# A change to a kernel

A Trainium2 kernel in raw Bass. Each change is traced through the code before it is run; then its result is given, and at the end why.

## The inputs

From the reference program:

~~~python
D_MODEL = 1024
BATCH = 1
SEQ = 256
DEPTH = 2
N_MIXERS = 2
N_LAYERS_A = (DEPTH + 1) // 2
N_LAYERS_B = DEPTH // 2
A_HEADS = 4
A_QK_DIM = D_MODEL // (2 * A_HEADS)
A_V_DIM = D_MODEL // A_HEADS
A_CHUNK = 128
A_HQ = A_HEADS * A_QK_DIM
A_HV = A_HEADS * A_V_DIM
A_IN_COLS = 2 * A_HQ + 2 * A_HV + 2 * A_HEADS
B_HEADS = 8
B_HEAD_DIM = D_MODEL // (2 * B_HEADS)
B_V_DIM = 2 * B_HEAD_DIM
B_ROT_DIM = B_HEAD_DIM // 4
ROPE_THETA = 500000.0
Q_BLOCK = 128
B_IN_COLS = 3 * D_MODEL
N_EXPERTS = 16
N_GROUPS = 4
EXPERTS_PER_GROUP = N_EXPERTS // N_GROUPS
TOP_K = 2
D_EXPERT = 512
MOE_BLOCK = 128
EPS = 1e-6
RW_HEADS = 8
RW_HEAD = 64
RW_DIM = RW_HEADS * RW_HEAD
RW_LORA_W = 64
RW_LORA_A = 64
RW_LORA_G = 128
RW_SPLITS = [RW_DIM, 2 * RW_DIM, 3 * RW_DIM, 3 * RW_DIM + RW_LORA_W,
             3 * RW_DIM + RW_LORA_W + RW_LORA_A]
SG_GROUPS = 4
SG_CHUNK = 128
SG_GROUP_DIM = 128
SG_DIM = SG_GROUPS * SG_GROUP_DIM
AB_IN_DIM = AB_SHIFT_DIM + 2 * SG_DIM
MLA_HEADS = 16
def setup_inputs(seed=0):
    out = dict(first_inputs(seed))
    for name, value in second_inputs(seed + 1).items():
        if name != "x":
            out[name + "_2"] = value
    return out
def setup_inputs(seed=0):
    import zlib
    import numpy as np
    out = dict(_drawn_inputs(seed))
    spreads = {}
    factors = {'a_h_norm': 3.146,
     'b_q_norm': 5.425,
     'b_k_norm': 7.773,
     'b_lam_k1': 2.699,
     'b_lam_k2': 3.351,
     'b_o_norm': 3.678,
     'rw_w2_2': 8.0,
     'rw_a0_2': 2.877,
     'rw_k_k_2': 8.0,
     'rw_k_a_2': 4.887,
     'rw_gn_g_2': 8.0,
     'rw_gn_b_2': 7.707,
     'sg_ln_g_2': 8.0,
     'sg_ln_b_2': 8.0,
     'sg_b_2': 2.749,
     'mla_q_norm_2': 8.0,
     'mla_kv_norm_2': 8.0,
     'moe_b_group_2': 8.0,
     'moe_b_expert_2': 8.0}
    for name, (base, spread) in spreads.items():
        noise = np.random.default_rng([zlib.crc32(name.encode()), seed]).standard_normal(out[name].shape)
        drawn = base * np.exp(spread * noise) if base else spread * noise
        out[name] = jnp.asarray(drawn.astype(out[name].dtype))
    for name, factor in factors.items():
        out[name] = (out[name] * factor).astype(out[name].dtype)
    return out
~~~

## The kernel

This version passes the check below. Parts that the changes do not touch are left out, as marked.

~~~python
from contextlib import ExitStack, contextmanager
import math
import numpy as np
import concourse.bass as bass
from concourse import mybir
F32 = mybir.dt.float32
I32 = mybir.dt.int32
ALU = mybir.AluOpType
ACT = mybir.ActivationFunctionType
AX_X = mybir.AxisListType.X
P = 128
D = 1024
KT = D // P
S = 256
# ... lines 15 to 76 left out
    names, at, parts = {}, 0, []
# ... lines 78 to 108 left out
def stage(nc, tag, names):
    names = names.split()
    with ExitStack() as held:
        sems = [held.enter_context(nc.semaphore(f"{tag}_{n}", num=STAGE_SEM0 + i)) for i, n in enumerate(names)]
# ... lines 113 to 115 left out
def linker(eng, sem):
    count = [0]
    def link(ins):
        count[0] += 1
        ins.then_inc(sem, 1)
        eng.wait_ge(sem, count[0])
    return link
def marker(eng, sem):
# ... lines 124 to 128 left out
    def need(mark_no):
        eng.wait_ge(sem, mark_no)
# ... lines 131 to 133 left out
class Chip:
# ... lines 135 to 140 left out
        self.H = sb("H", [P, KT, S])
        self.big = sb("scratch", [P, NBUF * BUF])
        self.B = [self.big[:, i * BUF:(i + 1) * BUF] for i in range(NBUF)]
        self.PS = ctx.enter_context(nc.psum_tensor("PS", [P, 8, BANK], F32))
        self.vec = sb("vec", [P, NVEC])
        self.mod = sb("mod", [P, 96])
# ... lines 147 to 151 left out
        self.ada_ones = sb("ada_ones", [P, 63])
        self.ident = sb("ident", [P, P])
        self.ones = sb("ones", [P, P])
# ... lines 155 to 159 left out
        self.plan = []
        self.used = 0
    def v(self, name, j=0, w=1):
        at, _ = VCOL[name]
        return self.vec[:, at + j:at + j + w]
    def const(self, name):
        at, w = self.cnames[name]
        return self.consts[:, at:at + w]
    def row(self, name, j=0, w=None):
        at, ww = RCOL[name]
        w = ww if w is None else w
        return self.t["rows"][0:1, at + j:at + j + w].to_broadcast([P, w])
    def unit(self, u):
        _, a, b = self.plan[u].shape
        return self.ring[:, u % RING, 0:a * b].rearrange("p (a b) -> p a b", b=b)
    def loaded(self, eng, u):
        eng.wait_ge(self.slot_loaded[u % RING], 16 * (u // RING + 1))
    def freed(self, u):
        return self.slot_free[u % RING]
    def load(self, sp, v):
        if v >= len(self.plan):
            return
        if v >= RING:
            sp.wait_ge(self.slot_free[v % RING], v // RING)
        sp.dma_start(self.unit(v), self.plan[v]).then_inc(self.slot_loaded[v % RING], 16)
    def refill(self, sp, u0, n):
        for u in range(u0, u0 + n):
            self.load(sp, u + RING)
def w_units(w, widths=None):
    k, n = w.shape
    v = w.rearrange("(k p) n -> p k n", p=P)
    out, at = [], 0
    widths = widths or [min(SLOT // (k // P), n)] * (n // min(SLOT // (k // P), n))
    for b in widths:
        out.append(v[:, :, at:at + b])
        at += b
# ... lines 196 to 202 stand in the diff
    for i, (u, _, _, _) in enumerate(tiles):
        if u is not None:
            last_of[u] = i
    with stage(nc, tag, "chain summed evicted late_evicted aside reply landed") as (
            block, chain, summed, evicted, late_evicted, aside, reply, landed):
        @block.sync
        def _(sp):
            for dst, src in loads:
                sp.dma_start(dst, src).then_inc(landed, 16)
            C.refill(sp, u0, units)
            if loads:
                sp.wait_ge(landed, 16 * len(loads))
        def gone(eng, i):
            if i in late:
                eng.wait_ge(late_evicted, sum(j in late for j in range(i + 1)))
            else:
                eng.wait_ge(evicted, sum(j not in late for j in range(i + 1)))
        @block.tensor
        def _(pe):
            seen = -1
            for i, (u, pairs, M, N) in enumerate(tiles):
                if i in tensor_at:
                    tensor_at[i](pe, aside, reply)
# ... lines 226 to 228 left out
                if i >= nb:
                    gone(pe, i - nb)
                if late.get(i) is not None:
                    gone(pe, late[i]) if late[i] >= 0 else pe.wait_ge(aside, -late[i])
                for k, (lhsT, rhs) in enumerate(pairs):
# ... lines 234 to 241 stand in the diff
                    continue
                eng.wait_ge(summed, i + 1)
# ... lines 244 to 249 stand in the diff
                evictions(act)
        else:
            @block.vector
            def _(dve):
                evictions(dve)
        if late or vector:
            @block.vector
            def _(dve):
                link = linker(dve, chain)
                if vector:
                    vector(dve, link, evicted, aside, reply, landed)
                for i in sorted(late):
                    dve.wait_ge(summed, i + 1)
                    late_evict(link, i, C.PS[0:tiles[i][2], i % nb, 0:tiles[i][3]]).then_inc(late_evicted, 1)
                if vector_end:
                    vector_end(dve, link, evicted)
    C.used += units
def cm_tiles(C, u, x, cols=None, m=P, kt=KT, at=0):
    w = C.unit(C.used + u)
    cols = cols or w.shape[2] - at
    return [(u, [(w[:, k, at + j * m:at + (j + 1) * m], x[:, k, :]) for k in range(kt)], m, S)
            for j in range(cols // m)]
def tm_tiles(C, u, x, kt=KT, cols=slice(None)):
    w = C.unit(C.used + u)
    return [(u, [(x[:, k, tt * P:(tt + 1) * P], w[:, k, cols]) for k in range(kt)], P, w[:, 0, cols].free_size())
            for tt in range(TT)]
def norm(C, tag, src, groups, per, mat, n, eps, sq, out, post=None, affine=None, center=None, floor=None,
# ... lines 277 to 286 left out
    with stage(nc, tag, "chain made mean_sum centered squared square_sum logged root scaled landed") as (
# ... lines 288 to 290 left out
        if loads:
            @block.sync
            def _(sp):
                for dst, s in loads:
                    sp.dma_start(dst, s).then_inc(landed, 16)
                sp.wait_ge(landed, 16 * len(loads))
        @block.vector
        def _(dve):
# ... lines 299 to 315 left out
            for b in range(banks):
                dve.wait_ge(root, b + 1)
# ... lines 318 to 325 left out
                for k in range(per):
                    nc.vector.scalar_tensor_tensor(affine[0][:, k, :], x[:, k, :], affine[1][:, k:k + 1], out[:, 0, :],
                                                   ALU.mult, ALU.mult).then_inc(scaled, 1)
        @block.scalar
        def _(act):
            for b in range(banks):
                for i in range(steps):
# ... lines 333 to 337 left out
                    nc.scalar.activation(sq[:, j:j + step, :], x[:, j:j + step, :], ACT.Square).then_inc(squared, 1)
            warm(C, ACT.Sqrt if by_root else ACT.Ln)
            for b in range(banks):
                o, total = out[:, b * gb:b * gb + gb, :], sums[:, b * gb:b * gb + gb, :]
                act.wait_ge(square_sum, b + 1)
# ... lines 343 to 345 left out
            if not by_root:
                for b in range(banks):
                    o = out[:, b * gb:b * gb + gb, :]
                    act.wait_ge(logged, b + 1)
                    nc.scalar.activation(o, o, ACT.Exp, scale=-0.5).then_inc(root, 1)
            if affine is not None:
                dst, _, bias = affine
                for k in range(per):
                    act.wait_ge(scaled, k + 1)
                    nc.scalar.activation(dst[:, k, :], dst[:, k, :], ACT.Identity, bias=bias[:, k:k + 1])
        @block.tensor
        def _(pe):
# ... lines 358 to 366 left out
            for b in range(banks):
                for g in range(b * gb, b * gb + gb):
                    for j in range(per):
                        tile = g * per + j
                        if tile % step == 0:
                            pe.wait_ge(squared, tile // step + 1)
                        last = nc.tensor.matmul(sums[:, g, :], mat, sq[:, tile, :],
                                                start=(j == 0), stop=(j == per - 1))
                last.then_inc(square_sum, 1)
def modulated_norm(C, tag, gain, shift, scale, loads=(), before=None):
# ... lines 377 to 384 left out
def layer_norm(C, tag, src, g, b, loads=(), before=None):
    norm(C, tag, src, 1, KT, C.ones[:, :], D, LN_EPS_COL, C.B[1], C.B[3][:, 0:S].unsqueeze(1),
         affine=(C.X[:, :, :], g, b), center=C.B[2], loads=loads, before=before)
ADA_BANK = 7
def ada_start(C):
    nc = C.nc
    with stage(nc, "ada_start", "silu cleared") as (block, silu, cleared):
        @block.scalar
        def _(act):
            nc.scalar.activation(C.small[:, 8:16], C.v("c", 0, 8), ACT.Silu).then_inc(silu, 1)
        @block.vector
        def _(dve):
            nc.vector.memset(C.ada_ones[:, :], 0.0).then_inc(cleared, 1)
            nc.vector.memset(C.ada_win[:, :, :], 0.0).then_inc(cleared, 1)
            dve.wait_ge(silu, 1)
            dve.wait_ge(cleared, 2)
            nc.vector.memset(C.ada_ones[:, 31:32], 1.0)
            nc.vector.tensor_copy(C.ada_win[:, :, 31:32], C.small[:, 8:16].unsqueeze(2))
def ada_unit(C, pe, at, u, last_u=23):
    C.loaded(pe, at)
    w = C.unit(at)
    for k in range(2):
        for g in range(4):
            last = C.nc.tensor.matmul(C.PS[32 * g:32 * g + 32, ADA_BANK, :], C.ada_win[:, 2 * g + k, 31 - u:63 - u],
                                      w[:, 2 * g + k, :], start=(k == 0 and (u == 0 or u == 12 and g > 0)), stop=(u == last_u and k == 1))
    last.then_inc(C.freed(at), 1)
def ada_fold(C, dve, link, at, acc):
    C.loaded(dve, at)
    w = C.unit(at)
    for k in range(KT):
        c = C.small[:, 8 + k:9 + k]
        last = C.nc.vector.tensor_scalar(acc, w[:, k, :], c, None, ALU.mult) if k == 0 else \
            C.nc.vector.scalar_tensor_tensor(acc, w[:, k, :], c, acc, ALU.mult, ALU.add)
# ... lines 418 to 423 stand in the diff
    rows = C.B[8][:, 512:1024]
    with stage(nc, tag, "chain summed taken turned") as (block, chain, summed, taken, turned):
        if units:
            @block.sync
            def _(sp):
                C.refill(sp, u0, units)
        @block.scalar
        def _(act):
            act.wait_ge(summed, 1)
            nc.scalar.copy(rows, C.PS[:, ADA_BANK, :]).then_inc(taken, 1)
        @block.tensor
        def _(pe):
            for u in range(units):
                ada_unit(C, pe, u0 + u, first + u, first + units - 1)
            nc.tensor.transpose(C.PS[:, 0, 0:P], C.ident[:, :], C.ident[:, :]).then_inc(summed, 1)
            pe.wait_ge(taken, 1)
            for j in range(4):
                last = nc.tensor.transpose(C.PS[:, 1, j * P:(j + 1) * P], rows[:, j * P:(j + 1) * P], C.ident[:, :])
            last.then_inc(turned, 1)
        @block.vector
        def _(dve):
            link = linker(dve, chain)
            dve.wait_ge(turned, 1)
            got = C.PS[:, 1, :].rearrange("p (j g u) -> p u j g", g=4, u=32)[:, first:first + n]
            m = C.mod[:, 4 * first:4 * (first + n)]
            link(nc.vector.tensor_reduce(m.rearrange("p (u j) -> p u j", j=4), got, AX_X, ALU.add))
            nc.vector.tensor_tensor(m, m, C.v("b_ada", 4 * first, 4 * n), ALU.add)
    C.used += units
def add_residual(C, gate):
    def evict(dve, i, ps):
        return C.nc.vector.scalar_tensor_tensor(C.X[:, i, :], ps, gate[:, i:i + 1], C.X[:, i, :], ALU.mult, ALU.add)
    return evict
def add_alpha(C, dst):
    def evict(dve, i, ps):
        return C.nc.vector.scalar_tensor_tensor(dst[:, i, :], C.X[:, i, :], ALPHA, ps, ALU.mult, ALU.add)
    return evict
def attention(C, tag, items, scale, causal, maps, scores, values, combine, buf, mask):
# ... lines 461 to 464 left out
    E = [buf[:, i * W:(i + 1) * W].rearrange("p (m k) -> p m k", m=maps) for i in range(4)]
    at = 4 * W
# ... lines 467 to 471 left out
    first = ((0, 1, 6, 7), (0, 6))[maps - 1]
    ahead = len(first)
    bank = lambda i, w0, w1: C.PS[:, first[i % ahead]:first[i % ahead] + maps, w0:w1]
    with stage(nc, tag, "chain scored limit expd probs transposed probs_T pv_done out") as (
# ... lines 476 to 546 left out
        def _(act):
            warm(C, ACT.Exp)
            for i in range(n + 4):
# ... lines 550 to 564 left out
                if i < n:
# ... lines 566 to 568 left out
                    for m in range(maps):
                        last = nc.scalar.activation(E[i % 4][:, m, 0:nks[i] * P], C.PS[:, first[i % ahead] + m, 0:nks[i] * P],
# ... lines 571 to 575 left out
def mlstm_loads(C):
    t, misc = C.t, C.B[4]
    return [(misc[:, 0:64].rearrange("p (k n) -> p k n", n=8),
             t["a_w_in"].rearrange("(k p) n -> p k n", p=P)[:, :, 3072:3080]),
            (misc[0:4, 64:64 + 512].rearrange("p (h m) -> p h m", h=4),
# ... lines 581 to 586 stand in the diff
    V = C.B[1].rearrange("p (t v) -> p t v", t=TT)
    O = tiles3(C.B[2])
    NUM = tiles3(C.B[3])
# ... lines 590 to 597 left out
    at = [i for i, x in enumerate(ML_UNITS) if x == "w"]
    tiles = cm_tiles(C, at[0], C.H) + cm_tiles(C, at[1], C.H) + tm_tiles(C, at[2], C.H) + tm_tiles(C, at[3], C.H) \
        + cm_tiles(C, at[4], C.H) + cm_tiles(C, at[5], C.H) \
        + [(None, [(wg[:, k, 4 * g:4 * g + 4], C.H[:, k, :]) for k in range(KT)], 4, S) for g in range(2)]
    def evict(act, i, ps):
# ... lines 603 to 612 left out
    fold_at = [C.used + i for i, x in enumerate(ML_UNITS) if x == "a"]
    FOLD = [C.B[7][:, i * 512:(i + 1) * 512] for i in range(2)]
    def fold(dve, link, evicted, aside, reply, landed):
        for n, at in enumerate(fold_at):
            if n >= 2:
                dve.wait_ge(reply, n - 1)
# ... lines 619 to 634 stand in the diff
            link = linker(dve, chain)
            link(nc.vector.memset(ones4, 1.0))
            link(nc.vector.scalar_tensor_tensor(tmp, gf, -1.0, gf, ALU.mult, ALU.max))
            dve.sem_inc(abs_z, 1)
# ... lines 639 to 642 left out
            dve.sem_inc(u_ready, 1)
# ... lines 644 to 648 left out
            dve.sem_inc(u_ready, 1)
        @block.scalar
        def _(act):
            act.wait_ge(abs_z, 1)
            nc.scalar.activation(tmp, tmp, ACT.Exp, scale=-1.0).then_inc(log1p, 1)
            act.wait_ge(log1p, 1)
# ... lines 655 to 667 stand in the diff
            last.then_inc(u_T, 1)
    Dm = [tiles3(C.B[6], 2 * i, 2) for i in range(2)]
    Wm = [tiles3(C.B[6], 4 + 2 * i, 2) for i in range(2)]
    r = C.B[7][:, 0:S]
# ... lines 672 to 680 stand in the diff
                if h >= 2:
                    pe.wait_ge(taken, h - 1)
                nc.tensor.matmul(C.PS[:, h % 2, 0:S], sel[:, h, :], negm, start=True, stop=True)
# ... lines 684 to 686 left out
                                            Q[:, h, :], start=True, stop=True)
                last.then_inc(scored, 1)
            start(0)
# ... lines 690 to 697 stand in the diff
                w = Wm[h % 2]
                for st in range(TT):
                    nc.tensor.matmul(C.PS[:, 4, 0:S], C.ones[:, :], w[:, st, :], start=(st == 0), stop=(st == 1))
# ... lines 701 to 706 left out
        def _(dve):
            link = linker(dve, chain)
# ... lines 709 to 715 left out
            for h in range(4):
# ... lines 717 to 731 left out
                link(nc.vector.tensor_tensor(NUM[:, 2 * h:2 * h + 2, :], C.PS[:, 5:7, 0:S],
                                             r.unsqueeze(1).to_broadcast([P, 2, S]), ALU.mult))
                dve.sem_inc(taken, 1)
        @block.scalar
        def _(act):
# ... lines 737 to 744 stand in the diff
            last = nc.vector.scalar_tensor_tensor(NUM[:, j, :], NUM[:, j, :], C.v("a_h_norm", j), R4[:, j // 2, :],
                                                  ALU.mult, ALU.mult)
# ... lines 747 to 754 stand in the diff
            (m[:, 1536:1792].bitcast(I32), C.t["positions"].to_broadcast([P, S])), (m[:, 1792:2048], C.row("lam"))]
def diff_attention(C):
    nc = C.nc
# ... lines 758 to 760 left out
    m = C.B[9]
    rot, mask, inv = m[:, 0:P], m[:, P:2 * P], m[:, 256:257]
    cos, sin, ang, k = (m[:, 512 + i * S:512 + (i + 1) * S] for i in range(4))
# ... lines 764 to 770 stand in the diff
        if i < 16:
            return nc.scalar.copy(K_[:, i - 8, :], ps)
        a, tt = divmod(i - 16, 2)
# ... lines 774 to 778 left out
    def tables(dve, link, aside):
# ... lines 780 to 792 left out
        dve.sem_inc(aside, 1)
        dve.wait_ge(aside, 2)
        nc.vector.tensor_scalar(lam[:, 4:5], lam[:, 2:3], lam[:, 3:4], LAM_INIT, ALU.subtract, ALU.add)
        nc.vector.tensor_scalar(C.small[:, 24:25], C.v("b_o_norm"), 1.0 - LAM_INIT, None, ALU.mult)
    def sines(act, aside):
        act.wait_ge(aside, 1)
        nc.scalar.activation(sin, ang, ACT.Sin)
        nc.scalar.activation(cos, k, ACT.Sin)
        nc.scalar.activation(lam[:, 2:4], lam[:, 0:2], ACT.Exp).then_inc(aside, 1)
    R8 = tiles3(C.B[6])
    chunks = []
    for n, (X, gain) in enumerate(((Q, C.v("b_q_norm")), (K_, C.v("b_k_norm")))):
        SQ, RT = tiles3(C.B[4 + n]), tiles3(C.B[6 + n])
        chunks += [(X[:, j:j + 2, :], gain, SQ[:, j:j + 2, :], RT[:, j:j + 2, :]) for j in range(0, KT, 2)]
# ... lines 807 to 815 stand in the diff
            act.wait_ge(square_sum, c + 1)
            nc.scalar.activation(chunks[c][3], two(4 + c % 2), ACT.Ln, bias=C.small[:, EPS_COL:EPS_COL + 1],
                                 scale=1.0 / 64).then_inc(logged, 1)
        def inverse_roots(act, cs):
            for c in cs:
                act.wait_ge(logged, c + 1)
                nc.scalar.activation(chunks[c][3], chunks[c][3], ACT.Exp, scale=-0.5).then_inc(root, 1)
        def scalar_part(i):
            def f(act, aside, evicted):
                if i == 2:
                    sines(act, aside)
                if i % 2 == 0 and i <= 16:
                    act.wait_ge(evicted, i)
                    square(i // 2 - 1)
                if i % 2 and 3 <= i:
                    log(act, (i - 3) // 2)
                if i == 10:
                    inverse_roots(act, range(4))
                if i == 17:
                    inverse_roots(act, range(4, 8))
# ... lines 836 to 841 stand in the diff
                    if c >= 2:
                        pe.wait_ge(logged, c - 1)
                    nc.tensor.matmul(two(4 + c % 2), C.ones64[:, :], chunks[c][2], start=True, stop=True).then_inc(square_sum, 1)
                for c in {12: (0,), 13: (1,), 14: (2,), 15: (3,), 18: (4, 5), 19: (6, 7)}.get(i, ()):
                    pe.wait_ge(normed, c + 1)
                    if c >= 2:
                        pe.wait_ge(roped, c - 1)
                    nc.tensor.matmul(two(6 + c % 2), rot, chunks[c][0], start=True, stop=True).then_inc(turned, 1)
# ... lines 850 to 856 stand in the diff
                    nc.vector.scalar_tensor_tensor(x, x, gain, r, ALU.mult, ALU.mult).then_inc(normed, 1)
                    dve.wait_ge(normed, c + 1)
                    nc.vector.tensor_tensor(r, x, wide(cos), ALU.mult).then_inc(scaled, 1)
                for c in cs:
                    x, _, tmp, r = chunks[c]
                    dve.wait_ge(turned, c + 1)
# ... lines 863 to 869 stand in the diff
              lambda h, kb: [(V[:, kb, h * P:(h + 1) * P], P, 0)],
              (lambda h, qb: O[:, h:h + 1, qb * P:(qb + 1) * P], lam[:, 4:5]), C.big[:, 5 * BUF:7 * BUF], mask)
    def post(link, b):
        o = O[:, 2 * b:2 * b + 2, :]
        nc.vector.scalar_tensor_tensor(o, o, C.small[:, 24:25], R8[:, 2 * b:2 * b + 2, :], ALU.mult, ALU.mult)
    norm(C, "da_on", O, 8, 1, C.ones[:, :], P, EPS_COL, C.B[4], R8, post)
    project(C, "da_out", cm_tiles(C, 0, O) + cm_tiles(C, 1, O), 2, add_residual(C, C.mod[:, 64:72]), on="dve")
# ... lines 877 to 880 left out
def mla(C):
# ... lines 882 to 885 left out
    CQ, CKV = tiles3(C.B[5], 0, 2), tiles3(C.B[5], 2, 2)
# ... lines 887 to 892 left out
    tiles = cm_tiles(C, 0, C.X) + cm_tiles(C, 1, C.X, m=96)
    def evict(act, i, ps):
# ... lines 895 to 902 left out
    both = tiles3(C.B[5], 0, 4)
# ... lines 904 to 907 left out
    tiles = cm_tiles(C, 0, CQ, m=96, kt=2)
# ... lines 909 to 923 left out
    def evict(act, i, ps):
# ... lines 925 to 933 left out
    order = sorted(late)
# ... lines 935 to 961 left out
def cross_attention(C, tag, src, gain, bias):
# ... lines 963 to 967 left out
    tiles = cm_tiles(C, 0, M) + cm_tiles(C, 1, M) + tm_tiles(C, 2, M) + tm_tiles(C, 3, M)
    first_q = len(tiles)
    tiles += cm_tiles(C, 4, C.X) + cm_tiles(C, 5, C.X)
    def evict(act, i, ps):
# ... lines 972 to 979 left out
    with ExitStack() as held:
        mean_sum, centered, squared, square_sum, logged, root, scaled, normed = (
# ... lines 982 to 987 left out
        def pe_squares(pe, aside, reply):
            for j in range(KT):
                if j % 2 == 0:
                    pe.wait_ge(squared, j // 2 + 1)
                last = nc.tensor.matmul(squares, C.ones[:, :], sq[:, j, :], start=(j == 0), stop=(j == KT - 1))
            last.then_inc(square_sum, 1)
        def dve_norm(dve, link, evicted, aside, reply, landed):
# ... lines 995 to 999 left out
            dve.wait_ge(root, 1)
            for j in range(KT):
                nc.vector.scalar_tensor_tensor(C.X[:, j, :], cen[:, j, :], gain[:, j:j + 1], r,
                                               ALU.mult, ALU.mult).then_inc(scaled, 1)
        def act_squares(act, aside, evicted):
            for j in range(0, KT, 2):
                act.wait_ge(centered, j // 2 + 1)
                nc.scalar.activation(sq[:, j:j + 2, :], cen[:, j:j + 2, :], ACT.Square).then_inc(squared, 1)
        def act_root(act, aside, evicted):
            act.wait_ge(square_sum, 1)
            nc.scalar.activation(r, squares, ACT.Ln, bias=C.small[:, LN_EPS_COL:LN_EPS_COL + 1], scale=1.0 / D).then_inc(logged, 1)
            act.wait_ge(logged, 1)
            nc.scalar.activation(r, r, ACT.Exp, scale=-0.5).then_inc(root, 1)
        def act_bias(act, aside, evicted):
            for j in range(KT):
                act.wait_ge(scaled, j + 1)
                nc.scalar.activation(C.X[:, j, :], C.X[:, j, :], ACT.Identity, bias=bias[:, j:j + 1]).then_inc(normed, 1)
        def pe_wait(pe, aside, reply):
            pe.wait_ge(normed, KT)
# ... lines 1019 to 1069 left out
def route(C, tag, M, X, hier):
    nc = C.nc
    E, G = M.E, 4
# ... lines 1073 to 1080 left out
        at = o[0]
# ... lines 1082 to 1091 left out
    with stage(nc, tag, "chain logits sig chosen ranks ex") as (block, chain, logits, sig, chosen, ranks, ex):
# ... lines 1093 to 1127 left out
        def _(dve):
# ... lines 1129 to 1159 left out
            if hier:
                link(nc.vector.tensor_reduce(s2, mk, AX_X, ALU.max))
                link(nc.vector.tensor_tensor(ghot_in[:, 8:10], s2, s1, ALU.subtract))
                dve.sem_inc(ex, 1)
            pick_first(nc, link, mk, iota1, h2, tmp, mx, sh)
            link(nc.vector.tensor_tensor(sel, h1, h2, ALU.add))
            dve.sem_inc(chosen, 1)
# ... lines 1167 to 1195 left out
    live, before, key, hit, one = (o1(i) for i in range(5))
# ... lines 1197 to 1230 left out
        last = nc.tensor.transpose(C.PS[0:w, 3, tt * P:(tt + 1) * P], M.pick_w[:, tt, 0:w], C.ident[:, :])
# ... lines 1232 to 1237 left out
def row_product(C, x, ws, bank, col=slice(None), ks=None):
# ... lines 1239 to 1253 left out
        last = nc.tensor.transpose(C.PS[:, bank, f * P:f * P + w], M.act[0:w, f * P:(f + 1) * P], C.ident[0:w, 0:w])
# ... lines 1255 to 1259 left out
        last = nc.tensor.matmul(C.PS[:, bank, j * S:(j + 1) * S], M.yg[0:w, d * P:(d + 1) * P], gT[0:w, :],
                                start=True, stop=True)
    return last
def accumulate(C, M, q, bank, done):
    nc = C.nc
    y = M.yacc[:, 2 * q:2 * q + 2, :].rearrange("p j t -> p (j t)")
    nc.vector.tensor_tensor(y, y, C.PS[:, bank, :], ALU.add).then_inc(done, 1)
def experts(C, tag, M, sources, halves):
# ... lines 1268 to 1272 left out
    with stage(nc, tag, names) as (block, picked, gathered, taken, first_done, gate_done, up_done, silu_done, act_ready, act_turned,
                                   actT_ready, down_done, y_taken, scattered, added, gT_moved, chain):
        @block.sync
        def _(sp):
            with sp.Fori(0, pairs - 1) as i:
                for j in range(6):
                    v = u0 + RING + j
                    src = sources[j // 2](2 * i + (2 + j % 2))
                    sp.wait_ge(C.slot_free[v % RING], i + v // RING)
                    sp.dma_start(C.unit(v), src).then_inc(C.slot_loaded[v % RING], 16)
            C.refill(sp, u0 + 6 * (pairs - 1), 6)
        @block.tensor
        def _(pe):
# ... lines 1286 to 1297 left out
            with pe.Fori(0, pairs) as p:
                pe.wait_ge(taken, p + 1)
                arrived(p, 0)
                first, second = [C.unit(u0), C.unit(u0 + 1)], [C.unit(u0 + 2), C.unit(u0 + 3)]
                if halves:
                    gate, up = slice(0, 512), slice(512, 1024)
                    row_product(C, M.xg, first, 2, gate, range(0, 4))
                    row_product(C, M.xg, first, 3, up, range(0, 4)).then_inc(first_done, 1)
# ... lines 1306 to 1308 left out
                else:
                    row_product(C, M.xg, first, 2).then_inc(gate_done, 1)
# ... lines 1311 to 1370 left out
def experts_left(C, tag, M, loads, gate, up):
    nc = C.nc
    names = "gate_in up_in down_in picked gathered taken gate_done silu_done act_ready act_turned actT_ready down_done y_taken scattered added"
    with stage(nc, tag, names) as (block, gate_in, up_in, down_in, picked, gathered, taken, gate_done, silu_done, act_ready, act_turned,
# ... lines 1375 to 1383 left out
        def _(sp):
            def body(n):
                e = entry(sp, 1, n, M.E - 1)
                parts = [(dst, src(e)) for dst, src in loads]
                sp.wait_ge(down_done, n + 1)
                for (dst, src), loaded in zip(parts, (gate_in, up_in, down_in)):
                    sp.dma_start(dst, src).then_inc(loaded, 16)
            blocks(sp, body)
        @block.tensor
        def _(pe):
            pe.sem_inc(down_done, 1)
# ... lines 1395 to 1415 left out
        def _(act):
            def body(n):
                act.wait_ge(gathered, n + 1)
                take_gathered(C, M, 64, taken)
                act.wait_ge(gate_done, n + 1)
                nc.scalar.activation(M.sil[0:64, :], C.PS[0:64, 2, :], ACT.Silu).then_inc(silu_done, 1)
                act.wait_ge(act_turned, n + 1)
                nc.scalar.copy(M.actT[:, :, 0:64],
                               C.PS[:, 4, :].rearrange("p (f c) -> p f c", c=P)[:, :, 0:64]).then_inc(actT_ready, 1)
                act.wait_ge(down_done, n + 2)
                nc.scalar.copy(M.yg[0:64, :], C.PS[0:64, 5:7, :].rearrange("p b n -> p (b n)")).then_inc(y_taken, 1)
            blocks(act, body)
        @block.vector
        def _(dve):
            dve.sem_inc(added, 1)
            def body(n):
                e, first = entry(dve, 1, n, M.E - 1), entry(dve, 9, n, S - 64)
# ... lines 1433 to 1459 left out
    both = M.ow_gu.rearrange("p (k n) -> p k n", k=KT)
# ... lines 1461 to 1489 left out
def mixer_ab(C, close):
    nc = C.nc
    B = C.B
    half = lambda b, i: tiles3(b, 4 * i, 4)
    PR = C.big[:, 0:14 * S].rearrange("p (j t) -> p j t", t=S)
# ... lines 1495 to 1506 left out
    tiles = cm_tiles(C, 0, C.X) + tm_tiles(C, 1, C.X) + cm_tiles(C, 2, C.X)
# ... lines 1508 to 1513 left out
    def evict(act, i, ps):
# ... lines 1515 to 1528 left out
    def gate_norm(dve, link, evicted, aside, reply, landed):
        for k in range(KT):
            close(k).then_inc(reply, 1)
# ... lines 1532 to 1539 left out
        nc.vector.tensor_scalar(var, var, 1.0 / P, LN_EPS, ALU.mult, ALU.add).then_inc(aside, 1)
        dve.wait_ge(aside, 2)
        link(nc.vector.reciprocal(var, var))
        link(nc.vector.tensor_tensor(z, z, full(var), ALU.mult))
        both = lambda x: x.unsqueeze(1).to_broadcast([P, TT, 512])
        link(nc.vector.tensor_tensor(Z, Z, both(lng), ALU.mult))
        nc.vector.tensor_tensor(Z, Z, both(lnb), ALU.add).then_inc(aside, 1)
        dve.wait_ge(evicted, 8)
        shift(dve, link, 12, 2, DF[0]).then_inc(aside, 1)
    def whole(pe, aside, reply):
        pe.wait_ge(reply, KT)
    def gate_root(act, aside, evicted):
        act.wait_ge(aside, 1)
        nc.scalar.activation(var, var, ACT.Sqrt).then_inc(aside, 1)
    def low_rank(act, aside, evicted):
        act.wait_ge(aside, 4)
        nc.scalar.activation(PR[0:64, 12, :], PR[0:64, 12, :], ACT.Tanh)
        nc.scalar.activation(PR[:, 13, :], PR[:, 13, :], ACT.Sigmoid)
    def mixed(link, i, ps):
        g, tt = divmod(i - first_mix, 2)
        c = slice(tt * P, (tt + 1) * P)
        link(nc.vector.tensor_tensor(q3[:, i - first_mix, :], ps, bs[:, g, :], ALU.add))
        return nc.vector.tensor_tensor(MIX[:, 4 + g, c], q3[:, i - first_mix, :], U[:, g, c], ALU.mult)
# ... lines 1563 to 1566 left out
    project(C, "ab_in", tiles, 6, evict, loads=mixer_ab_loads(C), late=late, late_evict=mixed, vector=gate_norm,
            vector_end=shifts, scalar_at={9: gate_root, first_mix + 8: low_rank}, tensor_at={0: whole})
# ... lines 1569 to 1572 left out
    tiles = [(None, [(w2[0:64, j * P:(j + 1) * P], PR[0:64, 12, :])], P, S) for j in range(4)] \
        + [(None, [(w2[64:128, j * P:(j + 1) * P], PR[64:128, 12, :])], P, S) for j in range(4)] \
        + [(None, [(g2[:, j * P:(j + 1) * P], PR[:, 13, :])], P, S) for j in range(4)]
    def evict(act, i, ps):
# ... lines 1577 to 1612 left out
    with stage(nc, "rw_scale", "chain expd bonus made turned") as (block, chain, expd, bonus, made, turned):
        @block.tensor
        def _(pe):
            for j in range(4):
                last = nc.tensor.matmul(C.PS[:, j // 2, (j % 2) * S:(j % 2 + 1) * S], C.ones64[:, :], E[:, j, :],
                                        start=True, stop=True)
            last.then_inc(bonus, 1)
            for n, src in enumerate((v, Bt, Kt)):
                if n:
                    pe.wait_ge(made, n)
                for tt in range(TT):
                    for j in range(4):
                        last = nc.tensor.transpose(C.PS[:, 2 + 2 * n + tt, j * P:(j + 1) * P],
                                                   src[:, j, tt * P:(tt + 1) * P], C.ident[:, :])
                last.then_inc(turned, 1)
        @block.scalar
        def _(act):
            nc.scalar.activation(Bt, CS, ACT.Exp, scale=-1.0).then_inc(expd, 1)
            nc.scalar.activation(Rt, CS, ACT.Exp).then_inc(expd, 1)
            nc.scalar.activation(At, LW, ACT.Exp).then_inc(expd, 1)
            act.wait_ge(expd, 3)
            for n, dst in enumerate((Vtok, Btok, Ktok)):
                act.wait_ge(turned, n + 1)
                nc.scalar.copy(dst, C.PS[:, 2 + 2 * n:4 + 2 * n, :])
        @block.vector
        def _(dve):
            link = linker(dve, chain)
            dve.wait_ge(expd, 1)
            link(nc.vector.tensor_tensor(Kt, K2, Bt, ALU.mult))
            nc.vector.tensor_tensor(Bt, BV, Bt, ALU.mult).then_inc(made, 2)
            dve.wait_ge(bonus, 1)
            nc.vector.tensor_tensor(BON, C.PS[:, 0:2, :].rearrange("p b (h t) -> p (b h) t", t=S), v, ALU.mult)
            dve.wait_ge(expd, 3)
            link(nc.vector.tensor_copy(PC, flat(Rt).rearrange("p (j c u) -> p j c u", j=4, u=RC)[:, :, :, RC - 1]))
            nc.vector.tensor_tensor(Rt, r, Rt, ALU.mult)
            nc.vector.scalar_tensor_tensor(At, At, -1.0, KK, ALU.mult, ALU.mult)
# ... lines 1649 to 1662 left out
    for tb in range(TT):
# ... lines 1664 to 1674 left out
        with stage(nc, f"rw_mat{tb}", "chain product masked turned") as (block, chain, product, masked, turned):
            @block.tensor
            def _(pe):
# ... lines 1678 to 1686 left out
                last.then_inc(turned, 1)
# ... lines 1688 to 1690 left out
                last.then_inc(turned, 1)
            @block.vector
            def _(dve):
# ... lines 1694 to 1697 left out
                dve.sem_inc(masked, 1)
                dve.wait_ge(product, 2)
                link(nc.vector.tensor_tensor(UM, bank8(2), m_d, ALU.mult))
                dve.sem_inc(masked, 1)
                dve.wait_ge(product, 3)
                link(nc.vector.tensor_tensor(NT, bank8(4), m_ltT, ALU.mult))
                dve.sem_inc(masked, 1)
# ... lines 1705 to 1709 left out
            def _(act):
                act.wait_ge(turned, 1)
                for hh in range(2):
                    nc.scalar.copy(X0[:, 4 * hh:4 * hh + 4, 0:64],
                                   C.PS[:, 2, :].rearrange("p (j c) -> p j c", c=P)[:, :, 64 * hh:64 * hh + 64])
                act.wait_ge(turned, 2)
                nc.scalar.copy(X0[:, :, 64:128], C.PS[:, 4, :].rearrange("p (i c) -> p i c", c=64))
        with stage(nc, f"rw_inv{tb}", "chain squared grown taken taken_T applied solved gturned") as (
                block, chain, squared, grown, taken, taken_T, applied, solved, gturned):
            @block.tensor
            def _(pe):
                for n in range(3):
# ... lines 1722 to 1726 left out
                    last.then_inc(squared, 1)
# ... lines 1728 to 1743 left out
            def _(act):
                for n in range(3):
                    act.wait_ge(squared, n + 1)
                    if n:
                        act.wait_ge(applied, n)
                    nc.scalar.copy(UM, bank8(0)).then_inc(taken, 1)
                for n, (dst, b) in enumerate(((Y, 0), (Zs, 2))):
                    act.wait_ge(applied, 4 + n)
                    nc.scalar.copy(dst[:, 0:4, :], bank8(b)[:, 0:4, :]).then_inc(solved, 1)
                act.wait_ge(gturned, 1)
                nc.scalar.copy(GT[:, :, tc], C.PS[:, 6, :].rearrange("p (j c) -> p j c", c=P))
            @block.vector
            def _(dve):
                link = linker(dve, chain)
                for n in range(3):
                    if n < 2:
                        dve.wait_ge(squared, n + 1)
# ... lines 1761 to 1765 left out
                    dve.sem_inc(grown, 1)
# ... lines 1767 to 1776 left out
                dve.sem_inc(solved, 1)
# ... lines 1778 to 1783 left out
    with stage(nc, "rw_seq", "chain state read sa update shown intra") as (block, chain, state, read, sa, update, shown, intra):
# ... lines 1785 to 1814 left out
        def _(dve):
            link = linker(dve, chain)
            link(nc.vector.memset(ST, 0.0))
            dve.sem_inc(state, 1)
            for c in range(S // RC):
# ... lines 1820 to 1823 left out
                dve.sem_inc(sa, 1)
# ... lines 1825 to 1831 left out
                dve.sem_inc(state, 1)
# ... lines 1833 to 1848 left out
    T = tiles3(B[0])
    project(C, "ab_out", cm_tiles(C, 0, MIX) + cm_tiles(C, 1, MIX), 2, add_alpha(C, T), on="dve",
            loads=cross_attention_loads(C))
# ... lines 1852 to 1865 stand in the diff
    for l in range(2):
        if l == 0:
            w = w_units(t["ab_w_in_2"], [512, 512, 512, 256, 512, 512])
            plan += w[4:6] + w[3:4] + w[0:3] + w_units(t["ab_w_out_2"])
        else:
            w = t["mla_w_in_2"]
            plan += w_units(w[:, 0:512]) + [w.rearrange("(k p) n -> p k n", p=P)[:, :, 448:544]]
            plan += w_units(t["mla_wq_b_2"]) + w_units(t["mla_wkv_b_2"]) + w_units(t["mla_w_out_2"])
        plan += w_units(t["xa_wkv_2"][l]) + w_units(t["xa_wq_2"][l]) + w_units(t["xa_wo_2"][l])
        v = moe2_rows(t, l)
        for e in range(0, 32, 2):
            plan += [w for x in v for w in (x[e], x[e + 1])]
    return plan
def two_blocks(nc, t, cnames, out):
    with ExitStack() as ctx:
        C = Chip(nc, t, ctx, cnames)
        C.plan = weight_plan(t)
        with stage(nc, "start", "landed") as (block, landed):
            @block.sync
            def _(sp):
                small = [(C.vec[:, :], t["vec"]), (C.ident[:, :], C.const("ident")), (C.ones[:, :], C.const("ones")),
                         (C.ones64[:, :], C.const("ones64")), (C.X[:, :, :], t["x_T"])] + mlstm_loads(C)
                for dst, src in small:
                    sp.dma_start(dst, src).then_inc(landed, 16)
                for v in range(RING):
                    C.load(sp, v)
                sp.wait_ge(landed, 16 * len(small))
            @block.vector
            def _(dve):
                for col, value in ((EPS_COL, EPS), (LN_EPS_COL, LN_EPS), (GN_EPS_COL, GN_EPS), (ONE_COL, 1.0)):
                    nc.vector.memset(C.small[:, col:col + 1], value)
# ... lines 1897 to 1899 left out
        for l in range(2):
            mod = C.mod[:, 48 * l:48 * l + 48]
# ... lines 1902 to 1914 left out
        with stage(nc, "end", "stored") as (block, stored):
            @block.sync
            def _(sp):
                sp.dma_start(out, C.X[:, :, :]).then_inc(stored, 16)
                sp.wait_ge(stored, 16)
# ... lines 1920 to 1971 left out
~~~

## The check

Each version is built for the chip and then run in the instruction-level simulator with its race detector on. The run must end, and the outputs must be finite and agree with the reference within bounds. A version can fail by a data race, a semaphore race, a deadlock, NaN or inf, wrong values, a read of memory that it has not written, or a refusal by the build. The simulator fills memory that was never written with NaN and refuses most reads of bytes that still belong to an earlier tile.

## Change 1, to the kernel above

~~~diff
--- before.py
+++ after.py
@@ -196,7 +196,7 @@
     assert at == n
     return out
 def project(C, tag, tiles, units, evict, on="act", nb=4, loads=(), late={}, late_evict=None,
-            vector=None, vector_end=None, scalar_at={}, tensor_at={}):
+            vector=None, vector_end=None, scalar_at={}, tensor_at={}, tensor_end=None, vector_at={}):
     nc = C.nc
     u0 = C.used
     last_of = {}
@@ -234,8 +234,13 @@
                     last = nc.tensor.matmul(C.PS[0:M, i % nb, 0:N], lhsT, rhs,
                                             start=(k == 0), stop=(k == len(pairs) - 1))
                 last.then_inc(summed, 1)
+            if tensor_end:
+                tensor_end(pe, aside, reply)
         def evictions(eng):
+            link = linker(eng, chain)
             for i, (u, _, M, N) in enumerate(tiles):
+                if i in vector_at:
+                    vector_at[i](eng, link, aside, reply)
                 if i in scalar_at:
                     scalar_at[i](eng, aside, evicted)
                 if i in late:
@@ -244,6 +249,8 @@
                 if u is not None and last_of[u] == i:
                     eng.sem_inc(C.freed(u0 + u), 1)
                 evict(eng, i, C.PS[0:M, i % nb, 0:N]).then_inc(evicted, 1)
+            if len(tiles) in vector_at:
+                vector_at[len(tiles)](eng, link, aside, reply)
         if on == "act":
             @block.scalar
             def _(act):
@@ -418,6 +425,14 @@
         if k < KT - 1:
             link(last)
     return last
+def ada_columns(C, pe, fold, bank, at):
+    for j in range(4):
+        last = C.nc.tensor.matmul(C.PS[:, bank, at + j:at + j + 1], fold[:, j * P:(j + 1) * P], C.ones[:, 0:1],
+                                  start=True, stop=True)
+    return last
+def ada_bias(C, dve, first, n, bank, at):
+    m = C.mod[:, 4 * first:4 * (first + n)]
+    return C.nc.vector.tensor_tensor(m, C.PS[:, bank, at:at + 4 * n], C.v("b_ada", 4 * first, 4 * n), ALU.add)
 def ada_finish(C, tag, units=0, first=0, n=24):
     nc = C.nc
     u0 = C.used
@@ -581,6 +596,8 @@
              C.const("sel")[0:4, :].rearrange("p (h m) -> p h m", h=4)),
             (misc[:, 576:704], C.const("key_le"))]
 ML_UNITS = "wawawaawaawawa"
+ML_OUT_UNITS = "wawaaa"
+DA_UNITS = "wawaawaawaawaw"
 def mlstm(C):
     nc = C.nc
     Q, K_ = tiles3(C.B[0], 0, 4), tiles3(C.B[0], 4, 4)
@@ -619,16 +636,15 @@
             link(ada_fold(C, dve, link, at, FOLD[n % 2]))
             dve.sem_inc(C.freed(at), 1)
             dve.sem_inc(aside, 1)
+        dve.wait_ge(reply, 8)
+        ada_bias(C, dve, 4, 8, ADA_BANK, 0)
     def add_up(n):
         def f(pe, aside, reply):
-            u = 4 + n
             pe.wait_ge(aside, n + 1)
-            nc.tensor.matmul(C.PS[0:32, ADA_BANK, :], C.ada_ones[:, 31 - u:63 - u], FOLD[n % 2],
-                             start=(n == 0), stop=False).then_inc(reply, 1)
+            ada_columns(C, pe, FOLD[n % 2], ADA_BANK, 4 * n).then_inc(reply, 1)
         return f
     project(C, "ml_in", tiles, len(ML_UNITS), evict, vector=fold,
             tensor_at={i: add_up(n) for n, i in enumerate((3, 5, 7, 9, 10, 11, 15, 18))})
-    a0 = C.used
     with stage(nc, "ml_gate", "chain abs_z log1p u_ready u_T") as (block, chain, abs_z, log1p, u_ready, u_T):
         @block.vector
         def _(dve):
@@ -655,13 +671,8 @@
             nc.scalar.activation(tmp, tmp, ACT.Ln, bias=1.0).then_inc(log1p, 1)
             act.wait_ge(u_ready, 2)
             nc.scalar.activation(emt, emt, ACT.Exp)
-        @block.sync
-        def _(sp):
-            C.refill(sp, a0, 2)
         @block.tensor
         def _(pe):
-            for x in range(2):
-                ada_unit(C, pe, a0 + x, 12 + x)
             pe.wait_ge(u_ready, 1)
             for tt in range(TT):
                 last = nc.tensor.transpose(C.PS[:, 0, 4 * tt:4 * tt + 4], u[:, tt * P:(tt + 1) * P], C.ident[0:4, 0:4])
@@ -672,9 +683,6 @@
     dn = C.B[7][:, S:2 * S]
     with stage(nc, "ml_mix", "chain bcast clamped expd scored weighted summed taken") as (
             block, chain, bcast, clamped, expd, scored, weighted, summed, taken):
-        @block.sync
-        def _(sp):
-            C.refill(sp, a0 + 2, 10)
         @block.tensor
         def _(pe):
             def start(h):
@@ -690,8 +698,6 @@
             for h in range(4):
                 if h < 3:
                     start(h + 1)
-                for x in range(2 + 5 * h // 2, 2 + 5 * (h + 1) // 2):
-                    ada_unit(C, pe, a0 + x, 12 + x)
                 pe.wait_ge(weighted, h + 1)
                 if h:
                     pe.wait_ge(taken, h)
@@ -737,8 +743,6 @@
             for h in range(4):
                 act.wait_ge(clamped, h + 1)
                 nc.scalar.activation(Dm[h % 2], Dm[h % 2], ACT.Exp).then_inc(expd, 1)
-    C.used += 12
-    ada_finish(C, "ada_rest", first=4, n=20)
     R4 = tiles3(C.B[5], 0, 4)
     def post(link, b):
         for j in range(4 * b, 4 * b + 4):
@@ -747,8 +751,27 @@
         link(last)
         nc.vector.tensor_tensor(NUM[:, 4 * b:4 * b + 4, :], NUM[:, 4 * b:4 * b + 4, :], O[:, 4 * b:4 * b + 4, :], ALU.mult)
     norm(C, "ml_norm", NUM, 4, 2, C.ones[:, :], 256, EPS_COL, C.B[4], R4, post)
-    tiles = cm_tiles(C, 0, NUM) + cm_tiles(C, 1, NUM)
-    project(C, "ml_out", tiles, 2, add_residual(C, C.mod[:, 16:24]), on="dve")
+    at = [i for i, x in enumerate(ML_OUT_UNITS) if x == "w"]
+    tiles = cm_tiles(C, at[0], NUM) + cm_tiles(C, at[1], NUM)
+    fold_out = [C.used + i for i, x in enumerate(ML_OUT_UNITS) if x == "a"]
+    HELD = [C.B[0][:, i * 512:(i + 1) * 512] for i in range(4)]
+    def fold_one(n):
+        def f(dve, link, aside, reply):
+            link(ada_fold(C, dve, link, fold_out[n], HELD[n]))
+            dve.sem_inc(C.freed(fold_out[n]), 1)
+            dve.sem_inc(aside, 1)
+        return f
+    def biased(dve, link, aside, reply):
+        dve.wait_ge(reply, 4)
+        ada_bias(C, dve, 12, 4, ADA_BANK, 0)
+    def sum_one(n):
+        def f(pe, aside, reply):
+            pe.wait_ge(aside, n + 1)
+            ada_columns(C, pe, HELD[n], ADA_BANK, 4 * n).then_inc(reply, 1)
+        return f
+    project(C, "ml_out", tiles, len(ML_OUT_UNITS), add_residual(C, C.mod[:, 16:24]), on="dve",
+            vector_at={0: fold_one(0), 1: fold_one(1), 3: fold_one(2), 5: fold_one(3), 8: biased},
+            tensor_at={4: sum_one(0), 5: sum_one(1), 7: sum_one(2)}, tensor_end=sum_one(3))
 def diff_attention_loads(C):
     m = C.B[9]
     return [(m[:, 0:P], C.const("rot_b")), (m[:, P:2 * P], C.const("causal_add")), (m[:, 256:258], C.const("inv_b")),
@@ -764,7 +787,11 @@
     posi = m[:, 1536:1792].bitcast(I32)
     lamr = m[:, 1792:2048]
     lam = C.small[:, 16:24]
-    tiles = sum([cm_tiles(C, u, C.H) for u in range(4)], []) + tm_tiles(C, 4, C.H) + tm_tiles(C, 5, C.H)
+    at = [i for i, x in enumerate(DA_UNITS) if x == "w"]
+    tiles = sum([cm_tiles(C, u, C.H) for u in at[0:4]], []) + tm_tiles(C, at[4], C.H) + tm_tiles(C, at[5], C.H)
+    fold_at = [C.used + i for i, x in enumerate(DA_UNITS) if x == "a"]
+    HELD = [C.B[8][:, i * 512:(i + 1) * 512] for i in range(4)]
+    ADA_AT = 256
     def evict(act, i, ps):
         if i < 8:
             return nc.scalar.copy(Q[:, i, :], ps)
@@ -807,9 +834,15 @@
     two = lambda b: C.PS[:, b, :].rearrange("p (h t) -> p h t", t=S)
     wide = lambda x: x.unsqueeze(1).to_broadcast([P, 2, S])
     with ExitStack() as held:
-        squared, square_sum, logged, root, normed, scaled, turned, roped = (
+        squared, square_sum, logged, root, normed, scaled, turned, roped, folded, added_up, biased = (
             held.enter_context(nc.semaphore(f"da_{n}")) for n in (
-                "squared", "square_sum", "logged", "root", "normed", "scaled", "turned", "roped"))
+                "squared", "square_sum", "logged", "root", "normed", "scaled", "turned", "roped", "folded", "added_up", "biased"))
+        def fold(dve, link, n):
+            if n >= 4:
+                dve.wait_ge(added_up, n - 3)
+            link(ada_fold(C, dve, link, fold_at[n], HELD[n % 4]))
+            dve.sem_inc(C.freed(fold_at[n]), 1)
+            dve.sem_inc(folded, 1)
         def square(c):
             nc.scalar.activation(chunks[c][2], chunks[c][0], ACT.Square).then_inc(squared, 1)
         def log(act, c):
@@ -836,6 +869,11 @@
             return f
         def tensor_part(i):
             def f(pe, aside, reply):
+                for n in {4: (0,), 5: (1,), 7: (2,), 9: (3,), 10: (4,), 11: (5,), 17: (6,), 18: (7,)}.get(i, ()):
+                    pe.wait_ge(folded, n + 1)
+                    ada_columns(C, pe, HELD[n % 4], 3, ADA_AT + 4 * n).then_inc(added_up, 1)
+                if i == 19:
+                    pe.wait_ge(biased, 1)
                 if i % 2 and 3 <= i <= 17:
                     c = (i - 3) // 2
                     pe.wait_ge(squared, c + 1)
@@ -850,7 +888,14 @@
             return f
         def vector_part(dve, link, evicted, aside, reply, landed):
             tables(dve, link, aside)
+            for n in range(6):
+                fold(dve, link, n)
             for cs in (range(4), range(4, 8)):
+                if cs[0]:
+                    for n in range(6, 8):
+                        fold(dve, link, n)
+                    dve.wait_ge(added_up, 8)
+                    ada_bias(C, dve, 16, 8, 3, ADA_AT).then_inc(biased, 1)
                 for c in cs:
                     x, gain, _, r = chunks[c]
                     dve.wait_ge(root, c + 1)
@@ -863,7 +908,7 @@
                     link(nc.vector.tensor_tensor(tmp, two(6 + c % 2), wide(sin), ALU.mult))
                     dve.wait_ge(scaled, c + 1)
                     nc.vector.tensor_tensor(x, r, tmp, ALU.add).then_inc(roped, 1)
-        project(C, "da_in", tiles, 6, evict, vector=vector_part, scalar_at={i: scalar_part(i) for i in range(2, 18)},
+        project(C, "da_in", tiles, len(DA_UNITS), evict, vector=vector_part, scalar_at={i: scalar_part(i) for i in range(2, 18)},
                 tensor_at={i: tensor_part(i) for i in range(3, 20)})
     attention(C, "da_att", [(h, qb) for h in range(8) for qb in range(TT)], 64 ** -0.5, True, 2,
               lambda h, mm, qb, nk: [(Q[64 * mm:64 * mm + 64, h, qb * P:(qb + 1) * P], K_[64 * mm:64 * mm + 64, h, 0:nk * P])],
@@ -1852,14 +1897,16 @@
     return T
 def weight_plan(t):
     plan = []
-    ada0 = w_units(t["w_ada"][0])
+    def mixed(order, w, a):
+        return [next(w if x == "w" else a) for x in order]
+    ada0, ada1 = w_units(t["w_ada"][0]), iter(w_units(t["w_ada"][1]))
     plan += ada0[:4]
     for l in range(2):
         if l == 0:
-            w_in, rest = iter(w_units(t["a_w_in"][:, 0:3072])), iter(ada0[4:])
-            plan += [next(w_in if x == "w" else rest) for x in ML_UNITS] + w_units(t["w_ada"][1]) + w_units(t["a_w_out"])
+            plan += mixed(ML_UNITS, iter(w_units(t["a_w_in"][:, 0:3072])), iter(ada0[4:]))
+            plan += mixed(ML_OUT_UNITS, iter(w_units(t["a_w_out"])), ada1)
         else:
-            plan += w_units(t["b_w_in"]) + w_units(t["b_w_out"])
+            plan += mixed(DA_UNITS, iter(w_units(t["b_w_in"])), ada1) + w_units(t["b_w_out"])
         gu, dn = moe1_rows(t, l)
         for e in range(0, 16, 2):
             plan += [w for x in (gu[:, :, 0:4, :], gu[:, :, 4:8, :], dn) for w in (x[e], x[e + 1])]
~~~

### Trace

1. Hunks, in order.
- `project`: new hooks `tensor_end` (PE, after the last tile) and `vector_at` (evicting engine, with a new `link` on `chain`).
- `ada_columns`: four N=1 matmuls, `start=True, stop=True`, into `PS[:, bank, at+j]`. `ada_bias`: DVE add of PSUM columns and `b_ada` into `C.mod`.
- `ML_OUT_UNITS`: 2 w, 4 a. `DA_UNITS`: 6 w, 8 a.
- `ml_in`: column sums into bank 7, columns 0..31; `ada_bias` for `mod[16:48]`.
- `ml_gate`, `ml_mix`: refills, `ada_unit` calls, `C.used += 12` and `ada_finish("ada_rest")` removed.
- `ml_out`: four folds into `HELD` in `B[0]`; sums in bank 7; `mod[48:64]`.
- `da_in`: eight folds into `HELD` in `B[8]`; sums in bank 3, columns 256..287; `mod[64:96]`; semaphores `folded`, `added_up`, `biased`.
- `weight_plan`: `ada1` units interleaved, 4 then 8.

2. Counts. "wawaawaawaawaw" has w at 0, 2, 5, 8, 11, 13 and a at 1, 3, 4, 6, 7, 9, 10, 12. 4 + 8 = 12 units, matching the removed `C.used += 12`. `mod[48:64]` (layer 1 shift, scale) is written in `ml_out`, before layer 1's norm; the gate `mod[64:72]` is written in `da_in` and read in `da_out`. Column j of unit n holds `fold[:, j*P:(j+1)*P]` summed over partitions, the same (u, j) order that `ada_finish` produced.

3. Do four `start=True` matmuls in one bank destroy each other? The Trainium skill, "PSUM — Partial Sum Buffer", states that the first flag clears written-bits, not data. Each column is a single-matmul group, so earlier columns keep their values.

4. `ml_in`. PE writes bank 7 through `ada_columns(...).then_inc(reply, 1)`, eight times. DVE reads after `dve.wait_ge(reply, 8)`. `FOLD[n % 2]` reuse keeps `dve.wait_ge(reply, n - 1)`; the increment sits on the last of four matmuls, and the same page states that matmuls complete in program order. Ordered.

5. Removed blocks. Their waits were slot waits (`C.loaded`, `slot_free`) and the internal waits of `ada_finish`; the units move to stages that refill them with `len(ML_OUT_UNITS)` and `len(DA_UNITS)`. `chain` is now linked in `evictions` as well, but with `on="act"` `vector_at` is empty, so that link is never called; `ml_out` has no `vector`, so only one counter exists there.

6. `ml_out` by hand. Units: w0 at 0, a at 1, w1 at 2, a at 3, 4, 5. Tiles 0..3 use unit 0, tiles 4..7 unit 2. DVE: fold 0 (`aside`=1), evict 0, fold 1 (unit 3, `aside`=2), evict 1, evict 2, fold 2 (unit 4), free unit 0, evict 3, evict 4, fold 3 (unit 5), evicts 5..7, then `wait_ge(reply, 4)`. PE: `aside`≥1 at tile 4, ≥2 at tile 5, ≥3 at tile 7, ≥4 at the end; each is raised before the matching eviction. The refill stride of six units per expert pair in `experts` (`v = u0 + RING + j`, wait `i + v // RING`) works for RING = 6, in which case all six units were loaded earlier. No cycle. Bank 7 is read only after `reply` = 4. `B[0]` held Q and K, finished in `ml_mix`.

7. `da_in` ring, RING = 6. Unit v needs unit v−6 freed. Tiles 0-3 use u0, 4-7 u2, 8-11 u5, 12-15 u8, 16-17 u11, 18-19 u13. Fold 3 (u6) needs u0 freed at ACT tile 3. Fold 4 (u7) needs u1 and `added_up`≥1 (PE tile 4). u8 needs u2, freed at ACT tile 7; fold 5 (u9) follows it in SP order, and PE needs fold 5 only at tile 11. u10 needs u4; u11 needs u5 (ACT tile 11); u12, u13 need folds 3, 4. Folds 6, 7 come after the first rope group, which needs `turned` 4 from PE tile 15; PE needs them at 17, 18. `biased` needs `added_up` 8 (tile 18); tile 19 waits on it; `normed` 5, 6 at tile 18 come after `ada_bias`, which needs only the `ada_columns` issued first in that hook. No deadlock.

8. Bank 3 in `da_in`. `project` keeps `nb=4`, so tiles 3, 7, 11, 15, 19 write `PS[:, 3, 0:N]`, and ACT evicts them with `nc.scalar.copy(Q[:, i, :], ps)`. Tiles 3..15 have N = S = 256, so columns 256..287 are not overwritten; tile 19 (N up to 512) waits on `biased`. The data survive. Is the bank free of concurrent use? The Trainium skill, "PSUM — Partial Sum Buffer", states that two engines on one bank × quadrant collide even at disjoint columns.

9. Tile 4. PE finishes tile 3 into bank 3 with `then_inc(summed, 1)`, `summed` = 4. ACT passes `wait_ge(summed, 4)` and reads bank 3, columns 0..255, all 128 partitions. PE enters `tensor_at[4]`, whose only wait is `pe.wait_ge(folded, 1)`, then writes `PS[:, 3, 256:260]` on 128 partitions. `folded` comes from DVE fold 0, which waits on `tables`, the slot load and `chain`. `tables` waits `aside`≥2, raised by `sines` in ACT's hook at i = 2, before eviction 2, so it implies nothing about eviction 3. `gone(pe, i - nb)` comes after the hook and for i = 4 covers tile 0 only. Nothing orders ACT's read of tile 3 with this PE write to the same bank.

10. Later hooks. At i = 5, PE has waited `gone(0)` and `squared`≥1 (from i = 3; `square(0)` follows `evicted`≥2); `ada_columns` for n = 1 is issued before the `squared`≥2 wait, so eviction 3 is again unordered. At i = 7, `squared`≥2 was waited at i = 5, and `square(1)` follows `evicted`≥4: closed. At i = 9, waits so far are `gone(4)` and `squared`≥3 (`evicted`≥6); fold 3 needs only u0 freed; eviction 7 from bank 3 is unordered. At i = 17, `gone(12)` and `squared`≥7 (`evicted`≥14) leave eviction 15 open as well; `folded` 7 follows `turned` 4, a PE event, not ACT's.

11. `ada_bias` reads bank 3 on DVE after `added_up` 8. PE had then waited `squared`≥8 at i = 17, which follows `evicted`≥16, so eviction 15 is done; tile 19 waits `biased`. Closed. `HELD[n % 4]` reuse waits `added_up`≥n−3. Other users of `B[8]` during `da_in`, if any, are in left-out lines.

12. Legality: DVE `tensor_tensor` has one PSUM input; the matmul has fp32 128×128 stationary and a 128×1 moving operand, writes fp32 to PSUM. No new space beyond three semaphores.

13. Weighing. Values and indices hold, and no wait cycle forms. The first fault is the unordered pair in step 9: the PE write to bank 3, columns 256..259, against ACT's eviction of tile 3 from the same bank and quadrants, repeated at hooks 5, 9 and 17. The missing order is structural on every schedule. The bytes are disjoint, so a detector that tracked bytes alone would let it through; the forecast is a PSUM bank conflict in `da_in`.

Verdict before the run: it fails with a data race (chance of passing: 22 in 100).

### Result

The version failed with a data race.

~~~text
PsumBankConflict: PSUM bank conflict (core 0): PE WRITE(PS) and the earlier Activation READ(PS) both use PSUM bank 3, partitions 0-31, and nothing orders them: the earlier instruction is Activation instruction #164 and engine PE is only synchronized with Activation instructions through #161.
Prior Instruction I-2844 : ACT TensorCopy out=[dt.float32@scratch_set+768:[[20480, 128], [1, 256]]] in=[dt.float32@PS_set+1536:[[4096, 128], [1, 256]]]  update:S[da_in_evicted]++1
Current Instruction I-2595 :  PE Matmult wait:S[da_folded]>=1 out=[dt.float32@PS_set+1792:[[4096, 128], [1, 1]]] in=[dt.float32@ones_set:[[128, 128], [1, 1]], dt.float32@scratch_set+16384:[[20480, 128], [1, 128]]] start_tensor_calc=True stop_tensor_calc=True tile_size=(128, 128) tile_position=(0, 0) 
Prior Instruction Traceback:
  File
~~~

## Trying a fix

Steps 9 and 10 found this fault. PE instruction I-2595, waiting only on `da_folded` for 1, writes bank 3 at element 1792; ACT's I-2844, instruction #164, is tile 3's eviction, while PE is synchronized with ACT only through #161. The same gap stands at hooks 5, 9 and 17.

~~~diff
--- before.py
+++ after.py
@@ -870,7 +870,4 @@
         def tensor_part(i):
             def f(pe, aside, reply):
-                for n in {4: (0,), 5: (1,), 7: (2,), 9: (3,), 10: (4,), 11: (5,), 17: (6,), 18: (7,)}.get(i, ()):
-                    pe.wait_ge(folded, n + 1)
-                    ada_columns(C, pe, HELD[n % 4], 3, ADA_AT + 4 * n).then_inc(added_up, 1)
                 if i == 19:
                     pe.wait_ge(biased, 1)
@@ -881,4 +878,7 @@
                         pe.wait_ge(logged, c - 1)
                     nc.tensor.matmul(two(4 + c % 2), C.ones64[:, :], chunks[c][2], start=True, stop=True).then_inc(square_sum, 1)
+                for n in {5: (0, 1), 7: (2,), 9: (3,), 10: (4,), 11: (5,), 17: (6,), 18: (7,)}.get(i, ()):
+                    pe.wait_ge(folded, n + 1)
+                    ada_columns(C, pe, HELD[n % 4], 3, ADA_AT + 4 * n).then_inc(added_up, 1)
                 for c in {12: (0,), 13: (1,), 14: (2,), 15: (3,), 18: (4, 5), 19: (6, 7)}.get(i, ()):
                     pe.wait_ge(normed, c + 1)
~~~

Hooks 5, 9 and 17 now write after `squared` 2, 4 and 8, which follow `evicted` 4, 8 and 16, so tiles 3, 7 and 15 have left bank 3; hooks 7, 10, 11 and 18 inherit this. No wait is added, and the sums at hook 18 still precede the `normed` waits. Fold 4 waits until hook 5, which needs only folds 0 and 1 and ACT's hook 4. The risk left is a hidden user of `B[8]` or a numeric fault. Chance of passing: 84 in 100.

The patched version passed the check.

The run confirms that the patched version passes the simulator's check; it was not run on a chip. This is a cure: each sum in bank 3 now follows a `squared` wait that covers the latest eviction there, and no wait is added. It gives up the earlier place of the first sum, hook 4. Hooks 5, 9 and 17 were never tested alone. Passing `evicted` to the tensor hooks, for a direct wait, is another place to mend.

## Why change 1 failed

The deciding rule is in the Trainium skill, "PSUM — Partial Sum Buffer": two engines must not use one bank × quadrant at once, even at disjoint columns. Before the change only tile matmuls wrote bank 3 in `da_in`, and each reuse of the bank (tiles 7, 11, 15, 19) came behind `gone(pe, i - nb)`. The hook runs before that wait, so a write placed there must get its order from some other wait.

On a chip (not run), that page gives error status 1004 and mostly wrong reads whenever the two accesses overlap in time.

The trace in hindsight. Step 9 decided it, on the rule in step 8, and named the pair the message reports.

One slip, in step 8: "ACT evicts them with `nc.scalar.copy(Q[:, i, :], ps)`" holds for tiles 3 and 7 only; tiles 11 and 15 are copied to `K_`, and tile 19 takes the branch for i ≥ 16.

Steps 6 and 7, and the fold 3 remark in step 10, rested on RING = 6, inferred and not printed; step 11 left `B[8]` open. The patched version keeps `len(DA_UNITS)` and `HELD[n % 4]`, and the simulator found no fault in it. The message settles step 13's doubt: the detector tracks banks.

To carry over. When a change places a side result in the spare columns of a PSUM bank that a tile rotation also uses, check that each added access is ordered, by a direct wait or through other waits, against every access that another engine makes to the same bank × quadrant. Look first at hooks that run before the rotation's own wait. Disjoint columns do not separate two engines within one bank × quadrant.
